# A change to a kernel

A Trainium2 kernel in raw Bass for eight cores. Each change is traced through the code before it is run; then its result is given, and at the end why.

## The inputs

From the reference program:

~~~python
D_MODEL = 1024
BATCH = 1
SEQ = 1024
DEPTH = 1
CHUNK = 64
MIX_WIDTH = D_MODEL
HG_HEADS = 4
HG_DK = 128
HG_DV = 128
HG_WIDTH = HG_HEADS * HG_DV
SW_HEADS = 8
SW_KV_HEADS = 2
SW_GROUP = SW_HEADS // SW_KV_HEADS
SW_HEAD_DIM = 64
SW_WIDTH = SW_HEADS * SW_HEAD_DIM
SW_WINDOW = 128
SW_WIN_CHUNKS = SW_WINDOW // CHUNK
IN_SIZES = (HG_HEADS * HG_DK, HG_HEADS * HG_DK, HG_WIDTH, HG_WIDTH,
            SW_WIDTH, SW_KV_HEADS * SW_HEAD_DIM, SW_KV_HEADS * SW_HEAD_DIM)
IN_OFFS = tuple(int(v) for v in np.cumsum((0,) + IN_SIZES))
IN_COLS = IN_OFFS[-1]
PEER_HEADS = 8
PEER_NKEYS = 128
PEER_NEXP = PEER_NKEYS * PEER_NKEYS
PEER_DKEY = 256
PEER_HALF = PEER_DKEY // 2
PEER_TOPK = 16
PEER_BLOCK = 128
RMS_EPS = 1e-6
kernel_name = "hymba_hgrn2_swa_peer_block"
_drawn_inputs = setup_inputs
def setup_inputs(seed: int = 0) -> dict:
    key = jax.random.key(seed)
    ks = jax.random.split(key, 13)
    f32 = jnp.float32
    nrm = lambda k, shp, sc: jax.random.normal(k, shp, f32) * sc
    return {
        "x": nrm(ks[0], (BATCH, SEQ, D_MODEL), 1.0),
        "norm1_g": 1.0 + nrm(ks[1], (DEPTH, D_MODEL), 0.02),
        "w_in": nrm(ks[2], (DEPTH, D_MODEL, IN_COLS), D_MODEL ** -0.5),
        "hg_lb_logits": nrm(ks[3], (DEPTH + 1, HG_HEADS * HG_DK), 1.0),
        "hg_norm_g": 1.0 + nrm(ks[4], (DEPTH, HG_WIDTH), 0.02),
        "sw_sinks": nrm(ks[5], (DEPTH, SW_HEADS), 0.5),
        "w_out": nrm(ks[6], (DEPTH, MIX_WIDTH, D_MODEL), MIX_WIDTH ** -0.5),
        "norm2_g": 1.0 + nrm(ks[7], (DEPTH, D_MODEL), 0.02),
        "peer_wq": nrm(ks[8], (DEPTH, D_MODEL, PEER_HEADS * PEER_DKEY), D_MODEL ** -0.5),
        "peer_subkeys": nrm(ks[9], (DEPTH, PEER_HEADS, 2, PEER_NKEYS, PEER_HALF), PEER_HALF ** -0.5),
        "peer_u": nrm(ks[10], (DEPTH, PEER_NEXP, D_MODEL), D_MODEL ** -0.5),
        "peer_v": nrm(ks[11], (DEPTH, PEER_NEXP, D_MODEL), PEER_HEADS ** -0.5),
        "final_norm_g": 1.0 + nrm(ks[12], (D_MODEL,), 0.02),
    }
def setup_inputs(seed=0):
    import zlib
    import numpy as np
    out = dict(_drawn_inputs(seed))
    spreads = {}
    factors = {'hg_norm_g': 9.397, 'sw_sinks': 24.164, 'final_norm_g': 24.101, 'norm2_g': 11.208}
    for name, (base, spread) in spreads.items():
        noise = np.random.default_rng([zlib.crc32(name.encode()), seed]).standard_normal(out[name].shape)
        drawn = base * np.exp(spread * noise) if base else spread * noise
        out[name] = __import__('jax').numpy.asarray(drawn.astype(out[name].dtype))
    for name, factor in factors.items():
        out[name] = (out[name] * factor).astype(out[name].dtype)
    return out
~~~

## The kernel

This version passes the check below. Parts that the changes do not touch are left out, as marked.

~~~python
from contextlib import ExitStack
import numpy as np
import concourse.bass as bass
from concourse import mybir
P = 128
F32 = mybir.dt.float32
U32 = mybir.dt.uint32
ALU = mybir.AluOpType
ACT = mybir.ActivationFunctionType
AX_X = mybir.AxisListType.X
NCORES = 8
D = 1024
SEQ = 1024
DC = D // P
HC = DC // 2
HG = 4
HW = HG * P
SW_HEADS, SW_KV, HD, T = 8, 2, 64, 64
GROUP = SW_HEADS // SW_KV
KV = 2 * SW_KV * HD
LEVELS = 6
PH, NKEYS, TOPK = 8, 128, 16
NHK = PH * TOPK
UNITS = PH // 2
# ... lines 25 to 29 left out
NEG = -3.0e38
SCRATCH = 4096
# ... lines 32 to 42 stand in the diff
def batch_of(column):
    return next(n for n, cols in enumerate(BATCHES) if column < cols.stop)
def is_own(n):
    return n % 4 == 0
def shape_constants():
# ... lines 48 to 54 left out
    for n in range(LEVELS):
# ... lines 56 to 58 left out
        to = u[:, None]
# ... lines 60 to 107 left out
def build(nc, a):
    with ExitStack() as ctx:
        def sb(name, shape, dt=F32):
            return ctx.enter_context(nc.sbuf_tensor(name, shape, dt))
# ... lines 112 to 118 left out
        tiny, unit, undo = sb("tiny", [P, 1]), sb("unit", [P, 1]), sb("undo", [P, 1])
        esink = sb("esink", [P, GROUP])
        stat, own_root = sb("stat", [P, 4, BLOCKS]), sb("own_root", [P, 2])
        lb2 = sb("lb2", [P, 2, HW])
        wzi = sb("wzi", [P, 2, DC, HW])
# ... lines 124 to 132 stand in the diff
        ke = pick[:, 0:LEVELS]
        attn = sb("attn", [P, HG, T])
        qT, kT, qb = sb("qT", [P, HG, T]), sb("kT", [P, HG, T]), sb("qb", [P, HG, T])
        state, btot = sb("state", [P, HG, P]), sb("btot", [P, HG])
        swq, kvn = sb("swq", [P, 2 * P]), sb("kvn", [P, 2, P])
# ... lines 138 to 144 stand in the diff
        qn, qnT = sb("qn", [P, 2, P]), sb("qnT", [P, 2, P])
        ss = sb("ss", [P, 2, 2, NKEYS])
        skT = sb("skT", [P, 2, 4, NKEYS])
        h2_a = sb("h2", [P, D])
# ... lines 149 to 160 left out
        sumsq, xstat = sb("sumsq", [P, 4]), sb("xstat", [P, 4, 4])
        chunk = DC * HW
# ... lines 163 to 175 stand in the diff
        e_silu, r_silu = oS, swT[:].rearrange("p i t -> p (i t)")
        onehot = rest[:].rearrange("p n (k m) -> p n k m", k=TOPK)
        xs = [xs_a[:], rz[:]]
        h2 = [h2_a[:], x2[0].rearrange("p c t -> p (c t)")]
        gf = ez[:]
        def bank(n, k=1, parts=None):
# ... lines 182 to 193 stand in the diff
        nat_in = [sem(f"nat_in{n}") for n in range(BLOCKS)]
        wq_in, sk_in = ([sem(f"{name}{n}") for n in range(PH)] for name in ("wq_in", "sk_in"))
        uv_in = [sem(f"uv_in{n}") for n in range(RING)]
        S = {n: sem(n) for n in ("tab lbsm lbps lb xe dup dup_sb raw lexp ss ms rs ready xg xp z cap ex f logf suf esuf acc kd i vp stp part qg e_silu x_silu silu "
# ... lines 198 to 203 left out
        def _(sp):
            def load(to, src, done):
                sp.dma_start(to, src).then_inc(done, 16)
# ... lines 207 to 213 left out
            def x_block(n):
                load(x2[XBUF[n]], a["xT"][ORDER[n]], x_in[n])
            def squares_input(k):
                load(natural[k], a["x"][ORDER[k]], nat_in[k])
# ... lines 218 to 224 stand in the diff
            squares_input(0)
            x_block(1)
# ... lines 227 to 235 left out
            load(w_swkv, a["w_swkv"], L["swkv_in"])
            for k in range(2, BLOCKS):
                squares_input(k)
            sp.wait_ge(S["i"], 2)
# ... lines 240 to 246 stand in the diff
            load(wout[:], a["w_out"], L["wout_in"])
# ... lines 248 to 257 stand in the diff
            load(st[:], a["alibi"][1], L["alibi_in"])
            sp.wait_ge(S["s_ps"], 1)
            keys_in(2)
# ... lines 261 to 273 stand in the diff
            sp.wait_ge(S["i"], BLOCKS)
            queries_in(6)
            sp.wait_ge(S["q_ps"], 5)
            queries_in(7)
            sp.wait_ge(S["s_ps"], 5)
            keys_in(6)
            sp.wait_ge(S["s_ps"], 6)
            keys_in(7)
            for g in range(2):
                sp.wait_ge(S["fin"], 1 + g)
                sp.dma_start(a["out"][g * T:(g + 1) * T, 0:HW], xs[g][0:T, :]).then_inc(L["out_sem"], 16)
            sp.wait_ge(L["out_sem"], 64)
        @block.gpsimd
        def _(pool):
            def scale_x(n):
                pool.wait_ge(x_in[n], 16)
                x = x2[XBUF[n]]
                nc.gpsimd.tensor_tensor(x, x, g1c.unsqueeze(2).broadcast_to([P, DC, P]), ALU.mult).then_inc(S["xp"], 1)
            def gather(s):
# ... lines 293 to 301 stand in the diff
            pool.wait_ge(x_in[0], 16)
# ... lines 303 to 309 stand in the diff
                    pool.wait_ge(S["rows"], 1)
                elif s == 1:
                    pool.wait_ge(S["rows"], 2)
                elif s == TOPK // 2:
                    pool.wait_ge(S["rows"], 3)
# ... lines 315 to 322 stand in the diff
            v = nc.vector
            lb, neg_omlb = lb2[:, 0, :], lb2[:, 1, :]
            def scale_x(n):
                dve.wait_ge(x_in[n], 16)
                for half in range(2):
                    cs = slice(half * HC, (half + 1) * HC)
                    x = x2[XBUF[n]][:, cs]
                    v.tensor_tensor(x, x, g1c[:, cs].unsqueeze(2).broadcast_to([P, HC, P]), ALU.mult).then_inc(S["xg"], 1)
            def inverse_norms(b):
# ... lines 332 to 338 left out
            def cap(n):
                dve.wait_ge(S["z"], n + 1)
                v.tensor_scalar(ez[:], z_bank(n), stat[:, 2, n:n + 1], ARG_CAP, ALU.mult, ALU.min).then_inc(S["cap"], 1)
            def keys_and_forget(n):
# ... lines 343 to 354 left out
            def decayed_keys(n):
                dve.wait_ge(S["esuf"], n + 1)
                to = kdo if is_own(n) else kd
                v.tensor_tensor(to[:], to[:], kk[:], ALU.mult).then_inc(S["kd"], 1)
# ... lines 359 to 374 left out
            def window_scores(g):
# ... lines 376 to 384 left out
            def window_probs(g):
                dve.wait_ge(S["p"], g + 1)
                s.step(v.reduce_sum(ssum[:, 0, :], st[:], AX_X))
                s.step(v.tensor_tensor(ssum[:, 0, :], ssum[:, 0, :], esink[:], ALU.add))
                s.step(v.reciprocal(ssum[:, 1, :], ssum[:, 0, :]))
                v.tensor_tensor(st[:], st[:], ssum[:, 1, :].unsqueeze(2).broadcast_to([P, GROUP, P]), ALU.mult).then_inc(S["pn"], 1)
            def decayed(g, h):
                n = HG * g + h
                dve.wait_ge(S["E"], n + 1)
                if h == 0:
                    dve.wait_ge(S["qT"], g + 1)
                    dve.wait_ge(S["kT"], g + 1)
# ... lines 397 to 403 left out
            def weights(g, h):
                n = HG * g + h
                dve.wait_ge(S["hs"], n + 1)
                scores = ps[OWN, B_LS[g], 0:(LEVELS + 1) * T].rearrange("p (n t) -> p n t", n=LEVELS + 1)
                s.step(v.tensor_tensor(pick[OWN], scores, level[OWN], ALU.mult))
                v.reduce_sum(attn[OWN, h, :], pick[OWN].rearrange("p n t -> p t n"), AX_X).then_inc(S["at"], 1)
# ... lines 410 to 429 left out
            def turned_x(g):
                dve.wait_ge(S["XT"], g + 1)
                if g > 0:
                    dve.wait_ge(S["q_ps"], UNITS)
# ... lines 434 to 439 left out
            def inverse_norm(k, where):
                mean, root, tmp = (xstat[:, m, k:k + 1] for m in range(3))
# ... lines 442 to 450 left out
            def grown_state(g):
# ... lines 452 to 455 left out
                for h in range(HG):
                    done = v.scalar_tensor_tensor(state[:, h, :], state[:, h, :], btot[:, h:h + 1],
# ... lines 458 to 521 left out
            def choose(k, n):
# ... lines 523 to 555 left out
            def slot(n):
                g = n // (NHK // 2)
                dve.wait_ge(uv_in[n % RING], 16 * (n // RING) + 16)
                if n % (NHK // 2) == 0:
                    dve.wait_ge(S["h2"], 2 * (g + 1))
                v.scalar_tensor_tensor(u[n % RING], u[n % RING], 1.0, h2[g], ALU.mult, ALU.mult,
                                       accum_out=dots[:, n:n + 1]).then_inc(S["dot"], 1)
            def chosen(k, lo, hi):
                for step in range(lo, hi):
                    choose(k, step)
            def slots(lo, hi):
                for n in range(lo, hi):
                    slot(n)
# ... lines 569 to 586 left out
            keys_and_forget(0)
            inverse_norms(1)
            cap(1)
# ... lines 590 to 600 stand in the diff
            keys_and_forget(2)
            window_probs(0)
            cap(3)
            weights(0, 0)
# ... lines 605 to 629 left out
            chosen(1, 0, 3)
            slot(1)
            chosen(1, 3, 6)
# ... lines 633 to 718 stand in the diff
            slot(50)
            first_x(1)
# ... lines 721 to 758 left out
        def _(act):
            s = Steps(act, act_steps)
            f = nc.scalar.activation
            copy = nc.scalar.copy
            def squares(k):
                act.wait_ge(nat_in[k], 16)
                f(natural[k], natural[k], ACT.Square, accum_out=stat[:, 0, k:k + 1]).then_inc(S["ss"], 1)
            def root(b):
                cols = BATCHES[b]
                act.wait_ge(S["ms"], b + 1)
                s.step(f(stat[:, 2, cols], stat[:, 1, cols], ACT.Ln))
                f(stat[:, 2, cols], stat[:, 2, cols], ACT.Exp, scale=-0.5).then_inc(S["rs"], 1)
            def exps(n):
                act.wait_ge(S["cap"], n + 1)
                s.step(f(ez[:], ez[:], ACT.Exp))
                s.step(f(rz[:], ez[:], ACT.Ln, bias=unit[:], scale=LN_SCALE))
                f(rz[:], rz[:], ACT.Exp, bias=undo[:], scale=-1.0).then_inc(S["ex"], 1)
# ... lines 776 to 780 left out
            def decay_suffix(n):
                act.wait_ge(S["suf"], n + 1)
                if n % 4 > 1:
                    act.wait_ge(S["stp"], n)
                elif n == 4:
                    act.wait_ge(S["kdv"], 1)
                f((kdo if is_own(n) else kd)[:], bank(B_SUF), ACT.Exp).then_inc(S["esuf"], 1)
            def values(n):
# ... lines 789 to 794 left out
                f((vo if is_own(n) else vp)[:], bank(B_I), ACT.Copy, scale=stat[:, 2, n:n + 1]).then_inc(S["vp"], 1)
            def own_roots(g):
                act.wait_ge(S["dup"], g + 1)
                copy(own_root[:, g:g + 1], bank(B_DUP[g])[:, 0:1]).then_inc(S["dup_sb"], 1)
# ... lines 799 to 807 stand in the diff
                    done = copy(lb2[:, k], bank(B_LB + k))
                done.then_inc(S["lb"], 1)
            def part_scaled(g):
                act.wait_ge(S["part"], g + 1)
                act.wait_ge(S["dup_sb"], g + 1)
                if g > 0:
                    act.wait_ge(S["on"], g)
                    act.wait_ge(S["raw"], 1)
                f(qg[:], raw_parts if g > 0 else bank(B_PART[g]), ACT.Copy, scale=own_root[:, g:g + 1]).then_inc(S["qg"], 1)
            def exps_silu(g):
                act.wait_ge(S["e_silu"], g + 1)
                s.step(f(e_silu, e_silu, ACT.Exp))
                s.step(f(r_silu, e_silu, ACT.Ln, bias=unit[:], scale=LN_SCALE))
                f(r_silu, r_silu, ACT.Exp, bias=undo[:], scale=-1.0).then_inc(S["x_silu"], 1)
            def window_scaled(g):
# ... lines 823 to 833 stand in the diff
            def keys_turned(g):
                act.wait_ge(S["KT"], g + 1)
                copy(kT[:], bank(B_KT[g])[:, 0:HG * T].rearrange("p (h t) -> p h t", h=HG)).then_inc(S["kT"], 1)
            def window_turned(g):
                act.wait_ge(S["TR"], g + 1)
                act.wait_ge(S["silu"], g + 1)
                copy(swT[:], bank(B_TR[g], 1, 4)).then_inc(S["swT"], 1)
# ... lines 841 to 844 left out
            def probs_turned(g):
                act.wait_ge(S["PT"], g + 1)
                copy(pT[:], bank(B_PT[g], 1, GROUP)).then_inc(S["pT"], 1)
            def window_mixed(g):
# ... lines 849 to 855 stand in the diff
                if n > 0:
                    act.wait_ge(S["hs"], n)
                f(dec[:].rearrange("p n t -> p (n t)"), bank(B_D[g])[:, 0:(LEVELS + 1) * T], ACT.Exp).then_inc(S["E"], 1)
# ... lines 859 to 862 left out
            def output_root():
                act.wait_ge(S["oms"], 1)
                s.step(f(ostat[OWN, 1, :], ostat[OWN, 0, :], ACT.Ln))
                f(ostat[OWN, 1, :], ostat[OWN, 1, :], ACT.Exp, scale=-0.5).then_inc(S["ors"], 1)
# ... lines 867 to 873 left out
            def x_root(k):
                act.wait_ge(S["xms"], k + 1)
                s.step(f(xstat[:, 1, k:k + 1], xstat[:, 0, k:k + 1], ACT.Ln))
                f(xstat[:, 1, k:k + 1], xstat[:, 1, k:k + 1], ACT.Exp, scale=-0.5).then_inc(S["xrs"], 1)
            def peer_queries(k):
                act.wait_ge(S["q_ps"], k + 1)
                if k > 0:
                    act.wait_ge(S["qT_ps"], k)
                copy(qn[:].rearrange("p n d -> p (n d)"), bank(B_Q)[:, 0:2 * P]).then_inc(S["qn"], 1)
            def peer_turned(k):
                act.wait_ge(S["qT_ps"], k + 1)
                if k > 0:
                    act.wait_ge(S["s_ps"], k)
                copy(qnT[:].rearrange("p n d -> p (n d)"), bank(B_Q)[:, 2 * P:4 * P]).then_inc(S["qnT"], 1)
            def peer_scores(k):
                act.wait_ge(S["s_ps"], k + 1)
                act.wait_ge(S["xroot"], k // UNITS + 1)
                if k > 1:
                    act.wait_ge(S["sx"], k - 1)
                f(ss[:, k % 2].rearrange("p n d -> p (n d)"), bank(B_S)[:, 0:2 * P], ACT.Copy,
                  scale=xstat[:, 1, k // UNITS:k // UNITS + 1]).then_inc(S["ss_sb"], 1)
            def normed_rows(g):
                act.wait_ge(S["H2"], g + 1)
                act.wait_ge(S["xroot"], g + 1)
                for half in range(2):
                    f(h2[g][:, half * HW:(half + 1) * HW], bank(B_H2[g] + half), ACT.Copy, scale=xstat[:, 1, g:g + 1]).then_inc(S["h2"], 1)
            def gate_exps(k):
                act.wait_ge(S["sx"], k + 1)
                f(gates[:, k, :], gates[:, k, :], ACT.Exp).then_inc(S["gx"], 1)
            def slot(n):
# ... lines 904 to 911 left out
                f(diag[:, n % DIAGS], pair[:, 0:T], ACT.Copy, scale=wts[:, n % DIAGS:n % DIAGS + 1]).then_inc(S["diag"], 1)
            def second_half_out(g):
                act.wait_ge(S["fin"], g + 1)
                act.dma_start(a["out"][g * T:(g + 1) * T, HW:D], xs[g][T:, :]).then_inc(L["out_sem"], 16)
            def exps_and_logs():
                nc.scalar.preload_act_table_set("natural_log_exp_and_others")
            def slots(lo, hi):
                for n in range(lo, hi):
                    slot(n)
# ... lines 921 to 926 left out
            f(lb2[0:1], lb2[0:1], ACT.Exp).then_inc(S["lexp"], 1)
# ... lines 928 to 935 stand in the diff
            exps(1)
            keys_turned(0)
# ... lines 938 to 957 stand in the diff
            window_exps(0)
            log_forget(2)
            probs_turned(0)
            exps(3)
# ... lines 962 to 968 left out
            decay_suffix(3)
            level_decays(0, 3)
            values(3)
            own_roots(1)
# ... lines 973 to 979 stand in the diff
            peer_queries(0)
            peer_turned(0)
            peer_scores(0)
            exps(4)
            peer_queries(1)
            queries_turned(1)
# ... lines 986 to 1056 stand in the diff
            slots(51, 53)
            peer_queries(4)
# ... lines 1059 to 1093 left out
        def _(pe):
            mm, tr = nc.tensor.matmul, nc.tensor.transpose
# ... lines 1096 to 1099 left out
                    pe.wait_ge(S["xp"], n)
# ... lines 1101 to 1108 stand in the diff
                    done = mm(z_bank(n), x2[XBUF[n]][:, c, :], wzi[:, 0, c, :], start=(c == 0), stop=(c == DC - 1))
                if hi == DC:
                    done.then_inc(S["z"], 1)
            def values(n, lo=0, hi=DC):
# ... lines 1113 to 1118 stand in the diff
                    done = mm(bank(B_I), x2[XBUF[n]][:, c, :], wzi[:, 1, c, :], start=(c == 0), stop=(c == DC - 1))
                if hi == DC:
                    done.then_inc(S["i"], 1)
            def suffix(n):
# ... lines 1123 to 1139 left out
            def state_step(n):
                pe.wait_ge(S["kd"], n + 1)
                pe.wait_ge(S["vp"], n + 1)
                if n == 4:
                    pe.wait_ge(S["state"], 2)
                    pe.wait_ge(S["mixsw"], 2)
# ... lines 1146 to 1156 left out
            def total_decays():
                pe.wait_ge(S["acc"], 5)
                pe.wait_ge(S["qnT"], UNITS)
# ... lines 1160 to 1162 left out
            def keys_turned(g):
# ... lines 1164 to 1171 left out
            def queries_turned(g):
# ... lines 1173 to 1175 left out
                else:
                    pe.wait_ge(S["raw"], 1)
# ... lines 1178 to 1180 left out
            def queries_and_gate(g, lo=0, hi=DC):
                if g == 0:
                    pe.wait_ge(S["cap"], 2)
# ... lines 1184 to 1194 left out
            def window_projected(g):
                if g == 0:
                    pe.wait_ge(L["swq_in"], 16)
# ... lines 1198 to 1205 stand in the diff
                        mm(to[kv * T:(kv + 1) * T, 0:KV], x[:, c, T:], w_swq[:, c, kv * KV:(kv + 1) * KV], start=(c == 0), stop=(c == DC - 1))
                for c in range(DC):
                    done = mm(to[:, KV:2 * KV], x[:, c, :], w_swkv[:, c, :], start=(c == 0), stop=(c == DC - 1))
                done.then_inc(S["swkv"], 1)
# ... lines 1210 to 1216 stand in the diff
                for n in range(2):
                    tr(to[:, n, :], swq[:, n * P:(n + 1) * P], ident[:])
                tr(to[:, 2, :], kvn[:, 0, :], ident[:])
                mm(to[0:T, 3, :], kvn[:, 0, T:], ident[:], start=True, stop=True)
                mm(to[T:, 3, :], kvn[:, 0, 0:T], ident[:], start=True, stop=True).then_inc(S["TR"], 1)
            def window_scores(g):
# ... lines 1223 to 1227 left out
                for n in range(2):
                    for odd in range(2):
                        rows_of = slice(odd * T, (odd + 1) * T)
                        for kv in range(SW_KV):
                            ts = slice(kv * T, (kv + 1) * T)
# ... lines 1233 to 1235 left out
            def probs_turned(g):
                pe.wait_ge(S["pn"], g + 1)
                for i in range(GROUP):
                    done = tr(bank(B_PT[g], 1, GROUP)[:, i, :], st[:, i, :], ident[:])
                done.then_inc(S["PT"], 1)
            def window_outputs(g):
# ... lines 1242 to 1248 left out
                done.then_inc(S["OT"], 1)
            def level_sums(g, h):
                n = HG * g + h
                if h == 0:
                    pe.wait_ge(S["logf"], 4 * g + 1)
                    pe.wait_ge(S["qT"], g + 1)
                    pe.wait_ge(S["kT"], g + 1)
# ... lines 1256 to 1259 left out
                mm(bank(B_D[g])[:, 0:(LEVELS + 1) * T], ffo[OWN, h * P:(h + 1) * P], sums[OWN], start=True, stop=True).then_inc(S["Dp"], 1)
            def level_scores(g, h):
# ... lines 1262 to 1269 left out
                mm(ps[OWN, B_LS[g], LEVELS * T:(LEVELS + 1) * T], kT[:, h, :], qT[:, h, :], start=True, stop=True).then_inc(S["hs"], 1)
# ... lines 1271 to 1283 left out
            def outputs_turned(g):
                pe.wait_ge(S["on"], g + 1)
                pe.wait_ge(S["E"], HG * (g + 1))
                if g > 0:
                    pe.wait_ge(S["vp"], BLOCKS)
# ... lines 1289 to 1291 left out
            def mixed_out(g, part, mix):
                if part == 1:
                    pe.wait_ge(S["mixsw"], g + 1)
                    if g == 0:
                        pe.wait_ge(L["wout_in"], 16)
                    else:
                        pe.wait_ge(S["cap"], BLOCKS)
# ... lines 1299 to 1312 left out
            def halves_summed(k, where):
# ... lines 1314 to 1322 stand in the diff
                for cc in range(HC):
                    if k % UNITS == 0 and cc == HC // 2:
                        pe.wait_ge(S["hT"], 2 * (k // UNITS) + 2)
# ... lines 1326 to 1330 left out
                done.then_inc(S["q_ps"], 1)
            def peer_turned(k):
                pe.wait_ge(S["qn"], k + 1)
                for n in range(2):
                    done = tr(bank(B_Q)[:, (2 + n) * P:(3 + n) * P], qn[:, n, :], ident[:])
                done.then_inc(S["qT_ps"], 1)
            def peer_scores(k):
# ... lines 1338 to 1348 stand in the diff
                pe.wait_ge(S["esuf"], 4 * (g + 1))
# ... lines 1350 to 1355 left out
            def slot(n):
                g, m = divmod(n, NHK // 2)
                pe.wait_ge(S["diag"], n + 1)
                for half in range(2):
                    done = mm(bank(B_ACC[g])[half * T:(half + 1) * T], diag[:, n % DIAGS], vr[n % RING][:, half * HW:(half + 1) * HW],
                              start=(m == 0), stop=(m == NHK // 2 - 1))
                done.then_inc(S["vd"], 1)
            def slots(lo, hi):
                for n in range(lo, hi):
                    slot(n)
# ... lines 1366 to 1376 left out
            def own_roots(g):
                pe.wait_ge(L["tables_in"], 32)
                pe.wait_ge(S["ready"], len(BATCHES) if g > 0 else 1)
# ... lines 1380 to 1387 stand in the diff
            keys_turned(0)
            suffix(0)
# ... lines 1390 to 1392 left out
            state_step(0)
            suffix(1)
# ... lines 1395 to 1401 stand in the diff
            level_sums(0, 0)
            window_scores(0)
            forgets(3)
# ... lines 1405 to 1434 left out
            peer_turned(0)
            peer_scores(0)
            peer_queries(1)
# ... lines 1438 to 1546 stand in the diff
            slot(47)
            mixed_out(1, 1, mix_sw)
# ... lines 1549 to 1585 left out
def lay_out(inputs):
# ... lines 1587 to 1599 left out
    small = [arr(g)[0].reshape(DC, P).T for g in ("norm1_g", "norm2_g")] + [arr("hg_norm_g")[0].reshape(HG, P).T]
# ... lines 1601 to 1627 left out
~~~

## The check

Each version is built for the chip and then run in the instruction-level simulator with its race detector on. The run must end, and the outputs must be finite and agree with the reference within bounds. A version can fail by a data race, a semaphore race, a deadlock, NaN or inf, wrong values, a read of memory that it has not written, or a refusal by the build. The simulator fills memory that was never written with NaN and refuses most reads of bytes that still belong to an earlier tile.

## Change 1, to the kernel above

~~~diff
--- before.py
+++ after.py
@@ -32,11 +32,10 @@
 RING = 7
 DIAGS = 8
 ORDER = [3, 2, 1, 0, 7, 6, 5, 4]
-XBUF = [0, 1, 1, 0, 1, 0, 1, 0]
+XBUF = [0, 1, 1, 0, 1, 0, 2, 1]
 BLOCKS = len(ORDER)
 BATCHES = [slice(0, 1), slice(1, 2), slice(2, 4), slice(4, 8)]
-QUARTER = [0, 1, 2, 3, 3, 0, 1, 2]
-KEYS_AT = [0, 1, 0, 1, 1, 0, 1, 0]
+QUARTER = [0, 1, 2, 3, 2, 3, 0, 1]
 SMALL = 2 * DC + HG + GROUP + TOPK
 PARTS = {"q": (0, HW), "z": (HW, HW), "i": (2 * HW, HW), "gate": (3 * HW, HW),
          "swq": (4 * HW, SW_HEADS * HD), "swkv": (4 * HW + SW_HEADS * HD, KV)}
@@ -124,9 +123,9 @@
         pool_mem = sb("pool", [P, 3 * DC * HW + DC * KV])
         wout = sb("wout", [P, DC, D])
         wq_a_mem = sb("wq_a", [P, DC * HW])
-        x_mem = sb("xblk", [P, 2 * DC * P + SMALL])
-        x2 = [x_mem[:, n * DC * P:(n + 1) * DC * P].rearrange("p (c t) -> p c t", c=DC) for n in (1, 0)]
-        x_first, small = x_mem[:, DC * P:], x_mem[:, 2 * DC * P:]
+        x_mem = sb("xblk", [P, 3 * DC * P + SMALL])
+        x2 = [x_mem[:, n * DC * P:(n + 1) * DC * P].rearrange("p (c t) -> p c t", c=DC) for n in (2, 0, 1)]
+        x_first, small = x_mem[:, 2 * DC * P:], x_mem[:, 3 * DC * P:]
         g1c, g2c, hgnc, sink, iota = (small[:, at:at + n] for at, n in ((0, DC), (DC, DC), (2 * DC, HG), (2 * DC + HG, GROUP), (2 * DC + HG + GROUP, TOPK)))
         ez, rz, ff, ffo, acc, kk, vp, vo, kd, kdo = (sb(n, [P, HW]) for n in ("ez", "rz", "ff", "ffo", "acc", "kk", "vp", "vo", "kd", "kdo"))
         dec, pick = sb("dec", [P, LEVELS + 1, T]), sb("pick", [P, LEVELS + 1, T])
@@ -138,7 +137,7 @@
         swT = sb("swT", [P, 4, P])
         st = sb("st", [P, GROUP, P])
         ssum, ostat = sb("ssum", [P, 2, GROUP]), sb("ostat", [P, 3, HG])
-        mix_hg, mix_sw = sb("mix_hg", [P, HG, T]), sb("mix_sw", [P, HG, T])
+        mix_hg, mix_sw = qb, kvn[:].rearrange("p n d -> p (n d)").rearrange("p (c t) -> p c t", c=HG)
         qg = sb("qg", [P, HW])
         xs_a = sb("xs", [P, HW])
         hT = sb("hT", [P, HC, 2, T])
@@ -163,13 +162,13 @@
         def streamed(at, width):
             return pool_mem[:, at:at + DC * width].rearrange("p (c n) -> p c n", c=DC)
         w_q, w_gate, w_swq, w_swkv = streamed(0, HW), streamed(2 * chunk, HW), streamed(chunk, HW), streamed(3 * chunk, KV)
-        rings = [pool_mem[:, 3 * chunk:3 * chunk + 2 * D]]
-        rings += [m[:, n * 2 * D:(n + 1) * 2 * D] for m, n in ((wq_a_mem, 0), (wq_a_mem, 1), (pool_mem, 0), (pool_mem, 1), (pool_mem, 2), (pool_mem, 3))]
+        rings = [m[:, n * 2 * D:(n + 1) * 2 * D] for m, n in ((wq_a_mem, 0), (wq_a_mem, 1), (pool_mem, 0), (pool_mem, 1), (pool_mem, 2), (pool_mem, 3))]
+        rings.append(pool_mem[:, 3 * chunk:3 * chunk + 2 * D])
         u, vr = [r[:, 0:D] for r in rings], [r[:, D:2 * D] for r in rings]
         wq_a = wq_a_mem[:].rearrange("p (c n) -> p c n", c=DC)
-        wq_of = [wq_a, w_q, w_swq, w_gate, w_gate, wzi[:, 0], wzi[:, 1], w_gate]
+        wq_of = [wq_a, w_q, w_gate, wzi[:, 0], w_gate, wzi[:, 0], wzi[:, 1], w_gate]
         x_own = [x2[0], wq_a_mem[:, 0:DC * P].rearrange("p (c t) -> p c t", c=DC)]
-        raw_parts, raw_swq, raw_kv = h2_a[:, 0:HW], h2_a[:, HW:HW + KV], h2_a[:, HW + KV:]
+        raw_parts = h2_a[:, 0:HW]
         natural = [wout[:, k, :] for k in range(BLOCKS)]
         pT = swT
         oS = st[:].rearrange("p i t -> p (i t)")
@@ -182,12 +181,12 @@
             v = ps[:, n:n + k, :].rearrange("p a b -> p (a b)")
             return v if parts is None else v.rearrange("p (h t) -> p h t", h=parts)
         B_I, B_SUF, B_KDV, B_Q, B_S = 1, 2, 3, 6, 7
-        B_PART, B_SWKV, B_QT, B_KT, B_TR, B_SC, B_PT, B_OT = (4, 6), (5, 7), (6, 5), (7, 5), (7, 2), (4, 2), (7, 3), (5, 3)
+        B_PART, B_SWKV, B_QT, B_KT, B_TR, B_SC, B_PT, B_OT = (4, 6), (5, 1), (6, 5), (7, 5), (7, 2), (4, 2), (7, 3), (5, 3)
         B_D, B_LS, B_O, B_ON, B_Y, B_XT, B_H2, B_ACC = (6, 5), (4, 5), (7, 5), (6, 1), (5, 0), (4, 1), (2, 2), (4, 5)
         B_END, B_LB, B_DUP, B_BT = 0, 6, (5, 6), 6
         OWN = slice(T, P)
         def z_bank(n):
-            return bank(4 if n == 1 else 0)
+            return bank({1: 4, 6: B_Q}.get(n, 0))
         L = {n: sem(n) for n in ("x4_in wz0_in wz1_in wz2_in wz3_in wi0_in wi1_in wi2_in wi3_in lb_in q0_in q1_in gate0_in gate1_in swq_in swkv_in tables_in alibi_in "
                                  "wout_in xs_in gf_in out_sem").split()}
         x_in = [sem(f"x_in{n}") for n in range(BLOCKS)]
@@ -218,7 +217,7 @@
             def queries_in(unit):
                 load(wq_of[unit], a["w_query"][QUARTER[unit]], wq_in[unit])
             def keys_in(unit):
-                load(skT[:, KEYS_AT[unit]], a["subkeysT"][:, 4 * QUARTER[unit]:4 * QUARTER[unit] + 4], sk_in[unit])
+                load(skT[:, unit % 2], a["subkeysT"][:, 4 * QUARTER[unit]:4 * QUARTER[unit] + 4], sk_in[unit])
             load(x_first, a["x_first"], x_in[0])
             load(lb2[0:1].rearrange("p k n -> p (k n)"), a["hg_lb_logits"], L["lb_in"])
             projection_in(0, "z")
@@ -240,7 +239,7 @@
             x_block(2)
             sp.wait_ge(S["silu"], 1)
             load(st[:], a["alibi"][0], L["alibi_in"])
-            sp.wait_ge(S["swkv"], 2)
+            sp.wait_ge(S["swkv"], 1)
             x_block(3)
             load(xs[0], a["x_own"][0], L["xs_in"])
             sp.wait_ge(S["ss"], BLOCKS)
@@ -248,10 +247,11 @@
             keys_in(0)
             keys_in(1)
             sp.wait_ge(S["part"], 2)
-            for unit in range(UNITS):
+            for unit in range(3):
                 queries_in(unit)
             sp.wait_ge(S["i"], 3)
             x_block(4)
+            x_block(6)
             sp.wait_ge(S["i"], 4)
             x_block(5)
             sp.wait_ge(S["silu"], 2)
@@ -261,13 +261,9 @@
             sp.wait_ge(S["s_ps"], 2)
             keys_in(3)
             sp.wait_ge(S["i"], 5)
-            x_block(6)
-            sp.wait_ge(S["i"], 6)
             x_block(7)
             sp.wait_ge(S["z"], BLOCKS)
-            queries_in(5)
-            sp.wait_ge(S["s_ps"], 3)
-            keys_in(5)
+            queries_in(3)
             sp.wait_ge(S["f"], BLOCKS)
             load(xs[1], a["x_own"][1], L["xs_in"])
             load(gf, a["gf"], L["gf_in"])
@@ -293,9 +289,11 @@
                 if s >= RING:
                     pool.wait_ge(S["vd"], s - RING + 1)
                 elif s == 0:
+                    pool.wait_ge(S["q_ps"], 1)
+                elif s == 2:
+                    pool.wait_ge(S["q_ps"], 2)
+                elif s == 4:
                     pool.wait_ge(S["swkv"], 2)
-                elif s % 2 == 1:
-                    pool.wait_ge(S["q_ps"], (s + 1) // 2)
                 at = lead_row[:] if s == 0 else rows[:, s // TOPK, s % TOPK:s % TOPK + 1]
                 pool.indirect_dma_start(rings[s % RING], None, a["peer_uv"],
                                         bass.IndirectOffsetOnAxis(ap=at, axis=0)).then_inc(uv_in[s % RING], 16)
@@ -303,7 +301,7 @@
             scale_x(1)
             pool.wait_ge(L["x4_in"], 16)
             nc.gpsimd.tensor_tensor(x_own[1], x_own[1], g1c.unsqueeze(2).broadcast_to([P, DC, P]), ALU.mult).then_inc(S["xe"], 1)
-            for n in range(2, 6):
+            for n in range(2, 7):
                 scale_x(n)
             for s in range(NHK):
                 if s == 0:
@@ -315,8 +313,8 @@
                 elif s % TOPK == 0:
                     pool.wait_ge(S["rows"], s // TOPK + 3)
                 gather(s)
-                if s in (16, 27):
-                    scale_x(6 if s == 16 else 7)
+                if s == 18:
+                    scale_x(7)
         @block.vector
         def _(dve):
             s = Steps(dve, dve_steps)
@@ -590,11 +588,11 @@
             dve.wait_ge(L["tables_in"], 32)
             decayed_keys(0)
             keys_and_forget(1)
-            inverse_norms(2)
             cap_silu(0)
             decayed_keys(1)
             add_to_later(1)
             silu(0)
+            inverse_norms(2)
             cap(2)
             window_scores(0)
             decayed(0, 0)
@@ -633,86 +631,83 @@
             slot(2)
             chosen(1, 6, 10)
             slot(3)
-            chosen(1, 10, 13)
+            chosen(1, 10, 12)
             slot(4)
-            chosen(1, 13, 15)
-            slots(5, 7)
+            window_scores(1)
+            slot(5)
+            chosen(1, 12, 15)
+            slot(6)
             decayed(1, 0)
             slot(7)
+            cap(5)
             choose(1, 15)
             slot(8)
             chosen(2, 0, 2)
             slot(9)
-            window_scores(1)
+            chosen(2, 2, 4)
             slot(10)
             weights(1, 0)
             slot(11)
-            chosen(2, 2, 4)
+            window_probs(1)
+            decayed_keys(4)
             slot(12)
-            cap(5)
-            choose(2, 4)
+            keys_and_forget(5)
             slot(13)
-            chosen(2, 5, 8)
+            chosen(2, 4, 6)
             slot(14)
-            chosen(2, 8, 10)
+            chosen(2, 6, 9)
             slot(15)
-            window_probs(1)
+            chosen(2, 9, 11)
             slot(16)
-            decayed_keys(4)
-            keys_and_forget(5)
+            decayed(1, 1)
+            cap(6)
             slot(17)
-            decayed(1, 1)
+            chosen(2, 11, 13)
             slot(18)
-            chosen(2, 10, 12)
-            slot(19)
-            chosen(2, 12, 14)
-            slot(20)
             add_to_later(5)
-            choose(2, 14)
+            chosen(2, 13, 15)
+            slots(19, 21)
+            weights(1, 1)
+            decayed_keys(5)
             slot(21)
-            cap(6)
-            slot(22)
-            weights(1, 1)
-            slots(23, 25)
-            decayed_keys(5)
             keys_and_forget(6)
-            slots(25, 28)
+            slots(22, 24)
+            cap(7)
+            slots(24, 27)
             decayed(1, 2)
+            slot(27)
+            choose(2, 15)
             slot(28)
-            choose(2, 15)
-            slot(29)
-            cap(7)
-            chosen(3, 0, 2)
-            slot(30)
             add_to_later(6)
-            chosen(3, 2, 4)
+            slots(29, 31)
+            weights(1, 2)
             slot(31)
-            weights(1, 2)
+            decayed_keys(6)
             slot(32)
-            decayed_keys(6)
-            chosen(3, 4, 6)
-            slot(33)
             keys_and_forget(7)
-            slot(34)
+            slots(33, 35)
+            chosen(3, 0, 3)
+            slot(35)
+            chosen(3, 3, 6)
+            slot(36)
+            decayed(1, 3)
+            slot(37)
             chosen(3, 6, 9)
-            slot(35)
-            chosen(3, 9, 12)
-            slot(36)
-            chosen(3, 12, 15)
-            slot(37)
-            decayed(1, 3)
-            slots(38, 40)
+            slot(38)
             add_to_later(7)
-            slots(40, 42)
+            chosen(3, 9, 11)
+            slot(39)
+            chosen(3, 11, 13)
+            slot(40)
             weights(1, 3)
+            chosen(3, 13, 15)
+            slot(41)
             decayed_keys(7)
-            slots(42, 44)
+            slots(42, 45)
             choose(3, 15)
-            slots(44, 46)
             dve.wait_ge(S["stp"], BLOCKS)
             grown_state(1)
-            slot(46)
-            slots(47, 49)
+            slots(45, 49)
             outputs(1)
             slot(49)
             mixed(1)
@@ -799,9 +794,6 @@
             def second_parts():
                 act.wait_ge(S["part"], 2)
                 copy(raw_parts, bank(B_PART[1])).then_inc(S["raw"], 1)
-            def second_window():
-                act.wait_ge(S["swkv"], 2)
-                copy(h2_a[:, HW:], bank(B_SWKV[1])[:, 0:2 * KV]).then_inc(S["raw"], 1)
             def lower_bounds():
                 act.wait_ge(S["lbps"], 1)
                 for k in range(2):
@@ -823,11 +815,10 @@
                 act.wait_ge(S["swkv"], g + 1)
                 act.wait_ge(S["dup_sb"], g + 1)
                 if g > 0:
-                    act.wait_ge(S["OT"], g)
-                    act.wait_ge(S["raw"], 2)
+                    act.wait_ge(S["y"], g)
                 to = bank(B_SWKV[g])
-                f(swq[:], raw_swq if g > 0 else to[:, 0:KV], ACT.Copy, scale=own_root[:, g:g + 1])
-                f(kvn[:].rearrange("p n d -> p (n d)"), raw_kv if g > 0 else to[:, KV:2 * KV], ACT.Copy, scale=stat[:, 2, 4 * g:4 * g + 1]).then_inc(S["kv_sb"], 1)
+                f(swq[:], to[:, 0:KV], ACT.Copy, scale=own_root[:, g:g + 1])
+                f(kvn[:].rearrange("p n d -> p (n d)"), to[:, KV:2 * KV], ACT.Copy, scale=stat[:, 2, 4 * g:4 * g + 1]).then_inc(S["kv_sb"], 1)
             def queries_turned(g):
                 act.wait_ge(S["QT"], g + 1)
                 copy(qT[:], bank(B_QT[g])[:, 0:HG * T].rearrange("p (h t) -> p h t", h=HG)).then_inc(S["qT"], 1)
@@ -849,7 +840,7 @@
                 act.wait_ge(S["OT"], g + 1)
                 if g > 0:
                     act.wait_ge(S["y"], g)
-                copy(mix_sw[:], bank(B_OT[g])[:, 0:HG * T].rearrange("p (h t) -> p h t", h=HG)).then_inc(S["mixsw"], 1)
+                copy(mix_sw, bank(B_OT[g])[:, 0:HG * T].rearrange("p (h t) -> p h t", h=HG)).then_inc(S["mixsw"], 1)
             def level_decays(g, h):
                 n = HG * g + h
                 act.wait_ge(S["Dp"], n + 1)
@@ -928,8 +919,8 @@
             squares(0)
             root(0)
             lower_bounds()
+            exps(0)
             squares(1)
-            exps(0)
             values(0)
             root(1)
             log_forget(0)
@@ -938,20 +929,18 @@
             decay_suffix(0)
             own_roots(0)
             values(1)
-            squares(2)
-            squares(3)
             log_forget(1)
-            root(2)
             part_scaled(0)
             exps_silu(0)
             decay_suffix(1)
-            squares(4)
+            squares(2)
+            squares(3)
+            root(2)
             second_parts()
             window_scaled(0)
-            second_window()
-            for k in range(5, BLOCKS):
+            queries_turned(0)
+            for k in range(4, BLOCKS):
                 squares(k)
-            queries_turned(0)
             window_turned(0)
             exps(2)
             level_decays(0, 0)
@@ -973,7 +962,6 @@
             output_squares(0)
             output_root()
             part_scaled(1)
-            window_scaled(1)
             exps_silu(1)
             x_squares(0)
             x_root(0)
@@ -986,71 +974,69 @@
             normed_rows(0)
             peer_turned(1)
             gate_exps(0)
+            window_scaled(1)
+            peer_scores(1)
             log_forget(4)
             peer_queries(2)
-            peer_scores(1)
-            slot(0)
+            slots(0, 2)
+            keys_turned(1)
+            window_turned(1)
             peer_turned(2)
-            slot(1)
-            keys_turned(1)
-            slot(2)
+            slots(2, 4)
             peer_scores(2)
-            slot(3)
-            peer_queries(3)
             slot(4)
             exps_and_logs()
             level_decays(1, 0)
             gate_exps(1)
-            window_turned(1)
-            slot(5)
-            peer_turned(3)
-            slot(6)
-            peer_scores(3)
-            slot(7)
-            values(4)
-            slots(8, 15)
+            slots(5, 10)
             exps_and_logs()
             window_exps(1)
+            decay_suffix(4)
             exps(5)
-            decay_suffix(4)
-            level_decays(1, 1)
-            slots(15, 17)
-            values(5)
-            slots(17, 19)
+            slots(10, 12)
+            values(4)
+            slots(12, 15)
             exps_and_logs()
             log_forget(5)
+            level_decays(1, 1)
+            slot(15)
             probs_turned(1)
-            slots(19, 23)
-            window_mixed(1)
+            slots(16, 19)
             exps_and_logs()
             decay_suffix(5)
             exps(6)
-            slots(23, 27)
+            slot(19)
+            window_mixed(1)
+            slots(20, 25)
             exps_and_logs()
             log_forget(6)
             level_decays(1, 2)
+            exps(7)
             gate_exps(2)
-            slots(27, 31)
+            slots(25, 27)
+            values(5)
+            peer_queries(3)
+            slots(27, 30)
             exps_and_logs()
             decay_suffix(6)
-            exps(7)
-            slots(31, 33)
+            peer_turned(3)
+            slots(30, 33)
+            peer_scores(3)
+            slots(33, 35)
             values(6)
-            slots(33, 36)
             exps_and_logs()
             log_forget(7)
             level_decays(1, 3)
-            slots(36, 40)
+            slots(35, 39)
             exps_and_logs()
             decay_suffix(7)
-            gate_exps(3)
-            slots(40, 42)
+            slots(39, 42)
             values(7)
-            slots(42, 44)
+            slot(42)
             exps_and_logs()
             total_decays()
-            slot(44)
-            slots(45, 48)
+            gate_exps(3)
+            slots(43, 48)
             output_squares(1)
             slots(48, 51)
             x_squares(1)
@@ -1101,8 +1087,10 @@
             def forgets(n, lo=0, hi=DC):
                 if lo == 0:
                     x_ready(n)
-                    if n > 1:
-                        pe.wait_ge(S["cap"], n)
+                    if n == 6:
+                        pe.wait_ge(S["qnT"], 3)
+                    elif n > 1:
+                        pe.wait_ge(S["cap"], min(n, 6))
                 for c in range(lo, hi):
                     if n == 0 and c % 2 == 0:
                         pe.wait_ge(L[f"wz{c // 2}_in"], 16)
@@ -1113,6 +1101,8 @@
                 if lo == 0:
                     if n > 0:
                         pe.wait_ge(S["vp"], n)
+                    if n == 4:
+                        pe.wait_ge(S["kv_sb"], 2)
                 for c in range(lo, hi):
                     if n == 0 and c % 2 == 0:
                         pe.wait_ge(L[f"wi{c // 2}_in"], 16)
@@ -1198,8 +1188,8 @@
                     pe.wait_ge(L["swkv_in"], 16)
                     pe.wait_ge(S["dup_sb"], 1)
                 else:
-                    pe.wait_ge(S["kT"], 1)
-                x = x_own[g]
+                    pe.wait_ge(S["vp"], 4)
+                x = x2[XBUF[4 * g]]
                 to = bank(B_SWKV[g])
                 for c in range(DC):
                     for kv in range(SW_KV):
@@ -1210,7 +1200,7 @@
             def window_turned(g):
                 pe.wait_ge(S["kv_sb"], g + 1)
                 if g == 0:
-                    pe.wait_ge(S["raw"], 2)
+                    pe.wait_ge(S["kT"], 1)
                 else:
                     pe.wait_ge(S["h2"], 2)
                 to = bank(B_TR[g], 1, 4)
@@ -1314,9 +1304,11 @@
                 pe.wait_ge(S["xsq"], k + 1)
                 mm(bank(where)[:, 0:1], pair[:], sumsq[:, k:k + 1], start=True, stop=True).then_inc(S["xpr"], 1)
             def peer_queries(k):
-                pe.wait_ge(wq_in[k if k != 4 else 3], 16)
+                pe.wait_ge(wq_in[k if k not in (4, 5) else k - 2], 16)
                 if k > 0:
                     pe.wait_ge(S["qnT"], k)
+                if k == 3:
+                    pe.wait_ge(S["cap"], 7)
                 if k % UNITS == 0:
                     pe.wait_ge(S["dup_sb"], 2)
                     pe.wait_ge(S["hT"], 2 * (k // UNITS) + 1)
@@ -1338,11 +1330,11 @@
                 pe.wait_ge(S["qnT"], k + 1)
                 if k > 0:
                     pe.wait_ge(S["ss_sb"], k)
-                pe.wait_ge(sk_in[k if k != 4 else 3], 16)
+                pe.wait_ge(sk_in[k if k not in (4, 5) else k - 2], 16)
                 for n in range(2):
                     for par in range(2):
                         ts = slice(par * T, (par + 1) * T)
-                        done = mm(bank(B_S)[ts, n * P:(n + 1) * P], qnT[:, n, ts], skT[:, KEYS_AT[k], 2 * par + n, :], start=True, stop=True)
+                        done = mm(bank(B_S)[ts, n * P:(n + 1) * P], qnT[:, n, ts], skT[:, k % 2, 2 * par + n, :], start=True, stop=True)
                 done.then_inc(S["s_ps"], 1)
             def normed_rows(g):
                 pe.wait_ge(S["state"], 2 + g)
@@ -1380,8 +1372,9 @@
                 if g > 0:
                     pe.wait_ge(S["E"], HG)
                 mm(bank(B_DUP[g])[:, 0:1], pair[OWN], stat[OWN, 2, 4 * g:4 * g + 1], start=True, stop=True).then_inc(S["dup"], 1)
-            forgets(0)
+            forgets(0, 0, 6)
             lower_bounds()
+            forgets(0, 6, DC)
             values(0)
             forgets(1)
             values(1, 0, HC)
@@ -1395,7 +1388,6 @@
             queries_and_gate(1)
             state_step(1)
             window_projected(0)
-            window_projected(1)
             queries_turned(0)
             forgets(2)
             window_turned(0)
@@ -1438,109 +1430,110 @@
             queries_turned(1)
             normed_rows(0)
             peer_turned(1)
+            window_projected(1)
+            peer_scores(1)
             peer_queries(2)
-            peer_scores(1)
-            values(4, 0, 2)
-            peer_turned(2)
             slot(0)
             keys_turned(1)
+            window_turned(1)
+            peer_turned(2)
             slot(1)
-            peer_scores(2)
-            values(4, 2, 4)
+            forgets(5, 0, 2)
             slot(2)
             level_sums(1, 0)
-            peer_queries(3)
+            window_scores(1)
+            peer_scores(2)
+            forgets(5, 2, 3)
             slot(3)
-            window_turned(1)
-            peer_turned(3)
-            values(4, 4, 5)
+            forgets(5, 3, 5)
             slot(4)
             joined_x(0)
-            peer_scores(3)
+            forgets(5, 5, 6)
             slot(5)
-            values(4, 5, DC)
+            forgets(5, 6, DC)
             slot(6)
-            window_scores(1)
-            forgets(5, 0, 2)
+            suffix(4)
+            values(4, 0, 1)
             slot(7)
-            forgets(5, 2, 4)
+            values(4, 1, 3)
             slot(8)
             level_scores(1, 0)
-            forgets(5, 4, 5)
+            values(4, 3, 5)
             slot(9)
-            forgets(5, 5, 7)
+            values(4, 5, DC)
             slot(10)
-            forgets(5, 7, DC)
-            values(5, 0, 1)
+            forgets(6, 0, 2)
             slot(11)
-            suffix(4)
-            values(5, 1, 2)
+            forgets(6, 2, 4)
             slot(12)
             level_sums(1, 1)
-            values(5, 2, 4)
+            forgets(6, 4, 5)
             slot(13)
-            values(5, 4, 6)
+            probs_turned(1)
+            forgets(6, 5, 7)
             slot(14)
+            forgets(6, 7, DC)
+            slot(15)
+            forgets(7, 0, 2)
+            slot(16)
+            suffix(5)
+            slot(17)
+            window_outputs(1)
+            forgets(7, 2, 3)
+            slot(18)
+            level_scores(1, 1)
+            forgets(7, 3, 5)
+            slot(19)
+            forgets(7, 5, DC)
+            slot(20)
+            values(5, 0, 2)
+            slot(21)
+            state_step(4)
+            values(5, 2, 3)
+            slot(22)
+            level_sums(1, 2)
+            values(5, 3, 5)
+            slot(23)
+            values(5, 5, 6)
+            slot(24)
             values(5, 6, DC)
-            slot(15)
-            forgets(6, 0, 2)
-            slot(16)
-            forgets(6, 2, 4)
-            slot(17)
-            probs_turned(1)
-            forgets(6, 4, 5)
-            slot(18)
-            forgets(6, 5, 7)
-            slot(19)
-            forgets(6, 7, DC)
-            level_scores(1, 1)
-            slot(20)
-            suffix(5)
-            slot(21)
-            window_outputs(1)
+            slot(25)
+            peer_queries(3)
+            slot(26)
+            suffix(6)
+            slot(27)
+            state_step(5)
+            peer_turned(3)
+            slot(28)
+            level_scores(1, 2)
             values(6, 0, 2)
-            slot(22)
+            slot(29)
             values(6, 2, 4)
-            slot(23)
-            forgets(7, 0, 2)
-            slot(24)
-            level_sums(1, 2)
-            state_step(4)
-            slot(25)
-            forgets(7, 2, 4)
-            slot(26)
-            state_step(5)
-            forgets(7, 4, 5)
-            slot(27)
-            forgets(7, 5, DC)
-            slot(28)
-            suffix(6)
-            slot(29)
-            level_scores(1, 2)
-            values(6, 4, 5)
             slot(30)
-            values(6, 5, DC)
-            slots(31, 33)
+            peer_scores(3)
+            values(6, 4, 6)
+            slot(31)
+            values(6, 6, DC)
+            slot(32)
             level_sums(1, 3)
-            slot(33)
+            slots(33, 35)
+            state_step(6)
+            slot(35)
             values(7, 0, 2)
-            slot(34)
-            state_step(6)
-            values(7, 2, 3)
-            slot(35)
-            values(7, 3, 5)
             slot(36)
-            values(7, 5, 7)
+            suffix(7)
             slot(37)
-            suffix(7)
+            values(7, 2, 4)
             slot(38)
-            values(7, 7, DC)
+            level_scores(1, 3)
+            values(7, 4, 6)
             slot(39)
-            level_scores(1, 3)
-            slots(40, 42)
+            values(7, 6, DC)
+            slot(40)
             total_decays()
-            slots(42, 44)
+            slots(41, 43)
             state_step(7)
+            slot(43)
             slots(44, 47)
             outputs_inside(1)
             outputs_from_state(1)
~~~

### Trace

1. Hunks in order.
- `XBUF`, `QUARTER`: blocks 6 and 7 go to buffers 2 and 1; units 4 to 7 take quarters 2, 3, 0, 1; `KEYS_AT` goes.
- `x_mem` gains a third block; `x2` maps 0, 1, 2 to regions 2, 0, 1.
- `mix_hg` aliases `qb`; `mix_sw` aliases `kvn`.
- `rings` rotated, `wq_of` changed, raw window staging removed.
- `B_SWKV[1]` becomes 1; `z_bank(6)` becomes bank 6.
- SP: loads for x3, x6, x7, `queries_in(3)` and keys.
- Pool: gather waits, `scale_x` positions.
- DVE, ACT, PE: reordered lists; new waits on `cap`, `qnT`, `kv_sb`, `y`, `kT`, `vp`.

2. Does any x load hit a live block? Block 3 enters `x2[0]` after `swkv` 1. PE has by then run `queries_and_gate(1)` and `window_projected(0)`; the former reads `x_own[1]` in `wq_a_mem`. Block 4 enters `x2[1]` after `i` 3, which ends block 2. Block 5 enters `x2[0]` after `i` 4. Block 6 uses the fresh region 1. Block 7 enters `x2[1]` after `i` 5; PE issues `window_projected(1)` before `values(4)`, and the Trainium skill's TensorE page says matmuls complete in program order. `x_first` still spans region 2 and `small`, adjacent. Closed.

3. Does the Pool count still name blocks? `range(2, 7)` scales 2 to 6, then 7 follows `gather(18)`, so `xp` reaches n after block n. Gather 18 waits `vd` 12, that is PE slot 11; `forgets(7, 0, 2)` comes after slot 15. `x_in[7]` needs `i` 5, complete before PE slot 10. No cycle.

4. Is a ring written over live weights? Rings 0 and 1 cover `wq_a_mem` (4096 elements, 2048 each): gather 0 waits `q_ps` 1, unit 0. Rings 2 and 3 cover `w_q`: gather 2 waits `q_ps` 2, unit 1. Rings 4 and 5 cover `w_swq`, ring 6 covers `w_swkv` (8*256 = 2048): gather 4 waits `swkv` 2. `window_projected(1)` precedes PE slot 0, so that wait resolves. The ring order matches the waits.

5. Query weights and keys. Unit 2 sits in `w_gate`, and unit 4 has the same quarter 2. Unit 3 is loaded into `wzi[:, 0]` after `z` 8; PE runs `peer_queries(3)` after `forgets(7)`. Unit 5 reuses it, and `k - 2` names `wq_in[3]` and `sk_in[3]`. Unit 7 overwrites `w_gate` after `q_ps` 5, unit 6 fills `wzi[:, 1]` after `i` 8. Keys slots alternate: 2 after `s_ps` 1, 3 after 2, 6 after 5, 7 after 6. Units 4 to 7 still visit each quarter once.

6. Bank 6 for z of block 6. `forgets(6)` waits `qnT` 3, after ACT has copied both halves of `B_Q` for unit 2. `peer_queries(3)` waits `cap` 7, the count made by `cap(6)`. `total_decays` comes later. In bank 0, `forgets(7)` waits `cap` min(7,6) = 6, so `cap(5)` has read it. `z` rises 7 then 8 in PE order, matching `cap(6)` and `cap(7)`. Ordered.

7. Bank 1 for the second window projection. It waits `vp` 4, the copy of block 3's values. `values(4)` waits `kv_sb` 2, after ACT has drained it. In bank 7, `window_turned(0)` waits `kT` 1, the last reader of `B_KT[0]`; `B_SWKV[1]` no longer uses bank 7.

8. Does `kvn` as `mix_sw` get overwritten early? `window_mixed(g)` waits `OT` g+1, after `window_outputs` has finished. `window_scaled(1)` waits `y` 1, the same guard `window_mixed(1)` used for `mix_sw`. `mixed_out(1, 1, mix_sw)` comes after `mixsw` 2. Sizes agree: 2*128 = 4*64.

9. Does `qb` as `mix_hg` clash? `mixed(0)` depends on `outputs(0)`, which needs the state product that reads `qb`. The lines that rewrite `qb` for group 1 are left out. If in `decayed(1, 0)`, they follow DVE slot 0, which waits `h2`, derived from `y`. The printed lines show no earlier writer.

10. Could `suffix(4)` now overwrite bank 2 before DVE reads the scores? DVE has `window_scores(1)` before `slot(5)`; PE `suffix(4)` follows `slot(6)`, whose `diag` 7 comes from DVE slot 6. ScalarE and VectorE are strict FIFO. Covered. `window_turned(1)` waits `h2` 2 for bank 2.

11. Is there a cycle in the second group?
- Start: `level_decays(1, 0)` on ACT after slot 4 needs PE's sums after slot 2; `decayed(1, 0)` after DVE slot 6 needs only that.
- `exps(5)` before ACT slot 10 needs `cap(5)` after DVE slot 7 and `forgets(5)` before PE slot 6.
- Middle: `state_step(4)` after PE slot 21 needs `mixsw` 2, made after ACT slot 19 from `window_outputs(1)` after PE slot 17. `decay_suffix(6)` before ACT slot 30 needs `stp` 6, PE after slot 27.
- `peer_queries(3)` is on PE before slot 26, copied by ACT before slot 27; turned before PE slot 28; scored after slot 30; DVE uses it after slot 34.
- End: `state_step(7)` before PE slot 43 needs `vp` 8, ACT before slot 42. `choose(3, 15)` before DVE slot 45 follows `gate_exps(3)`, and gather 48 wants the rows of `chosen(3, 13, 15)`.
No cycle.

12. `ez` and `rz`: `keys_and_forget(5)` precedes `cap(6)`, `keys_and_forget(6)` precedes `cap(7)`; `exps(7)` may run early since it waits for `cap(7)`. `suffix(6)` precedes the `add_to_later` that follows it.

13. Early part: `inverse_norms(2)` after `silu(0)` needs squares 2 and 3, which ACT runs after `exps_silu(0)` and `decay_suffix(1)`; neither waits for it. `lower_bounds` inside `forgets(0)` uses banks 6 and 7, apart from bank 0.

14. Is `joined_x(0)`, now inside `forgets(5)`, on bank 0? Its body is left out; its place after slot 0 suits bank 4, but no printed line settles it. Growth: +4096 bytes for x, -2048 for the two mixes, net 2048; the total cannot be formed.

15. Every reused region traced has a wait or an in-order chain. The riskiest new access is z of block 6 in bank 6, closed by `pe.wait_ge(S["qnT"], 3)` and `pe.wait_ge(S["cap"], 7)`. Left-out lines on space and `joined_x` leave some doubt. The forecast is a pass.

Verdict before the run: it passes the check (chance of passing: 77 in 100).

### Result

The version passed the check.

## Why change 1 passed

A near version failed with a data race:

~~~text
RaceCondition: Single-core race (core 0)
READ(xblk) without proper synchronization with prior op WRITE(xblk) which is Pool instruction #12, but this READ is only synchronized with Pool instructions through #11.
Prior Instruction I-142 :  PL TensorTensor wait:S[x_in5]>=16 out=[dt.float32@xblk_set+2048:[[3112, 128], [1, 1024]]] in=[dt.float32@xblk_set+2048:[[3112, 128], [1, 1024]], dt.float32@xblk_set+3072:[[3112, 128], [1, 8], [0, 128]]] op=AluOpType.mult  update:S[xp]++1
[cut]
~~~

From that version to this one:

~~~diff
--- before.py
+++ after.py
@@ -302,5 +302,5 @@
             pool.wait_ge(L["x4_in"], 16)
             nc.gpsimd.tensor_tensor(x_own[1], x_own[1], g1c.unsqueeze(2).broadcast_to([P, DC, P]), ALU.mult).then_inc(S["xe"], 1)
-            for n in (2, 3, 4, 6, 5):
+            for n in range(2, 7):
                 scale_x(n)
             for s in range(NHK):
~~~

PE learns that Pool has scaled a block in `x2` through a plain count, `pe.wait_ge(S["xp"], n)`. That count names block n only if Pool scales the blocks in number order. The change gives block 6 its own region, so block 6 can be scaled before block 5. `for n in range(2, 7)` keeps the order: block 1 brings `xp` to 1, and blocks 2 to 6 bring it to 2 to 6. Block 7 follows `gather(18)`.

The near version used `(2, 3, 4, 6, 5)`. Block 6's multiply then brought `xp` to 5, and block 5's brought it to 6. `forgets(5)` waits for 5, so it could read `x2[0]` while block 5 was still being scaled.

The message fits. The unordered write waits `S[x_in5]>=16`, and it is at `xblk_set+2048`, which is region 2, where `x2[0]` lies (`XBUF[5]` = 0). It is Pool instruction #12, while the read is ordered only through #11, likely block 6's multiply. The reader is likely a matmul of `forgets(5)`; the message does not name it.

The code sets the rule: the count must follow the block order. The message shows the breach.

On a chip. No chip run of this version is shown, and a pass in the simulator leaves that open.

The trace in hindsight. The forecast was right. Step 3 decided it: it found that "`xp` reaches n after block n", which is the property the near version broke. Step 15 ranked z of block 6 in bank 6 as the riskiest access, whereas the near run broke at the scaling order. 

Step 9 rested on left-out lines for the rewrite of `qb`, and the end of step 11 did so for `gate_exps(3)` and the rows. Step 14 guessed at the bank of `joined_x(0)` and left the space total open. The pass settles, for build and simulator, the space, `joined_x(0)`, the `qb` reuse and the absence of a deadlock.

To carry over. When one counting semaphore stands for numbered blocks and the change reorders or re-buffers them, list which block makes each count, and match it with the block that each wait then reads.
